# A change to a kernel

A Trainium2 kernel in Tile. Each change is traced through the code before it is run; then its result is given, and at the end why.

## The inputs

From the reference program:

~~~python
D_MODEL = 1024
BATCH = 1
SEQ = 1024
DEPTH = 1
N_MIXERS = 4
GROUP_WIDTH = D_MODEL // N_MIXERS
HEAD_DIM = 64
BLOCK = 128
N_META = 16
SWA_HEADS = GROUP_WIDTH // HEAD_DIM
SWA_KV_HEADS = SWA_HEADS // 2
SWA_GROUP = SWA_HEADS // SWA_KV_HEADS
SWA_WINDOW = 128
DIFF_HEADS = GROUP_WIDTH // HEAD_DIM
DIFF_V_DIM = HEAD_DIM
DIFF_QK_DIM = HEAD_DIM // 2
RWKV_HEADS = GROUP_WIDTH // HEAD_DIM
RWKV_HEAD_SIZE = HEAD_DIM
DECAY_LORA = 64
AAA_LORA = 64
GATE_LORA = 128
CONV_CH = GROUP_WIDTH
CONV_WIDTH = 31
CONV_NORM_GROUPS = 4
REL_BUCKETS = 32
REL_MAX_DIST = 128
N_EXPERTS = 16
N_EXPERT_GROUPS = 4
EXPERTS_PER_GROUP = N_EXPERTS // N_EXPERT_GROUPS
TOP_K = 2
EXPERT_FF = 512
ALPHA = (2 * DEPTH) ** 0.25
BETA = (8 * DEPTH) ** -0.25
SWA_IN = (SWA_HEADS + 2 * SWA_KV_HEADS) * HEAD_DIM
DIFF_IN = 2 * DIFF_HEADS * 2 * DIFF_QK_DIM + DIFF_HEADS * DIFF_V_DIM
RWKV_IN = 3 * GROUP_WIDTH + DECAY_LORA + AAA_LORA + GATE_LORA
CONV_IN = 2 * CONV_CH
NEG = -1e30
~~~

## The kernel

This version passes the check below. Parts that the changes do not touch are left out, as marked.

~~~python
import math
from contextlib import ExitStack
import numpy as np
import concourse.bass as bass
import concourse.tile as tile
from concourse import mybir
from concourse.bass import ds
F32 = mybir.dt.float32
F32R = mybir.dt.float32r
BF16 = mybir.dt.bfloat16
I32 = mybir.dt.int32
AF = mybir.ActivationFunctionType
# ... lines 13 to 16 left out
P = 128
D = 1024
KT = D // P
S = 1024
NB = S // P
M = 16
NT = S + M
C = 64
NCH = 17
PADF = NCH * C - NT
NTP = NCH * C
NE = 16
EO = [4 * g + e for e in range(4) for g in range(4)]
FF = 512
CAP = 1024
ALPHA = 2.0 ** 0.25
NEG = -1e30
LAM0 = 0.8 - 0.6 * math.exp(-0.3 * 0)
DEC = math.exp(-0.5)
CW = 31
NC_ = 12
RAWS = 8
START = 14
EARLY = 4
NQ = 2
FIRST = slice(0, 4 * NQ - 3, 4)
LATE = 1
NEW = 3
HEARLY = 3
PREL = ("DVE", "Pool") * 4
PRE = len(PREL)
BO = (4, 5, 6, 7, 0, 1, 2, 3)
LATER = 1.5
GROUPS = ((4, 5), (6, 7), (0, 1), (2, 3))
SPREAD = 56.0
RPOST = (9.6, 57)
# ... lines 53 to 61 stand in the diff
IXAT = 10
LATN = 0.2
TPA = 4
PRA = dict(p6=10, p0=11, p2=12, p4=13, e0=14, p1=15, p3=16, p5=17, e1=18, c0=19, c1=21, p7=23)
D1 = .25
D2 = .35
DEARLY = 4
POOLC = ()
CH3 = [(0, 400), (400, 384), (784, 256)]
ENGINES = [mybir.EngineType.PE, mybir.EngineType.DVE, mybir.EngineType.Activation, mybir.EngineType.Pool, mybir.EngineType.SP]
def _const_arrays():
    p = np.arange(P)
    ident = np.eye(P)
    bd = (p[:, None] // 64 == p[None, :] // 64).astype(float)
    tri = (p[:, None] < p[None, :]).astype(float)
    s, t = p[:, None] % 64, p[None, :] % 64
    gmask = np.where(p[None, :] < 64, s < t, s <= t).astype(float)
    tt, ss = p[:, None] % 64, np.arange(64)[None, :]
    lev = [((tt // b) % 2 == 1) & (ss // b == tt // b - 1) for b in (2, 4, 8, 16, 32)]
    lev0 = (tt % 2 == 0) & (ss == tt + 1)
    id64 = (tt == ss)
    key = np.broadcast_to(16.0 - np.arange(16), (P, 16))
    cols = [ident, key, bd, tri, gmask, lev0] + lev + [id64]
    c1 = np.concatenate([np.asarray(c, np.float32) for c in cols], axis=1)
    e = np.arange(384)
    dist = 255 - e
    n = np.maximum(dist, 0)
    lr = np.log(np.maximum(n, 1).astype(np.float32) / np.float32(16)) / np.float32(math.log(8.0))
    large = np.minimum(16 + (lr * 16).astype(np.int32), 31)
    bk = np.where(n < 16, n, large)
    oh = np.zeros((2, 33, 384), np.float32)
# ... lines 93 to 98 left out
class Slot:
    def __init__(self, ring):
        self.ring, self.users = ring, []
class Step:
    pass
class O:
    pass
class Steps:
    LAT = LATN
    def __init__(self, rings):
        self.bufs, self.taken, self.todo = rings, {r: [] for r in rings}, []
    def add(self, eng, cost, fn, deps=(), prio=0.0, take=(), use=()):
        s = Step()
        s.eng, s.cost, s.fn, s.prio, s.end = eng, cost, fn, prio, None
        s.deps = [d for d in deps if d is not None]
        s.take, s.n = list(take), len(self.todo)
        for r in list(take) + list(use):
            r.users.append(s)
        self.todo.append(s)
        return s
# ... lines 119 to 159 left out
        assert all(s.end is not None for s in self.todo)
# ... lines 161 to 163 left out
def build(tc, A, out, dbg=None, upto=99):
# ... lines 165 to 167 left out
    V, G, ACT, T, SY = nc.vector, nc.gpsimd, nc.scalar, nc.tensor, nc.sync
# ... lines 169 to 177 left out
    def bank(tag, bufs, name=None):
        return ps.tile([P, 512], F32, name=name or tag, tag=tag, bufs=bufs)
    c0_ = cp.tile([P, 144], F32, name="c0_")
    SY.dma_start(c0_, A["c_one"][:, 0:144])
    ident, key16 = c0_[:, 0:128], c0_[:, 128:144]
# ... lines 183 to 185 left out
    cq = su.enter_context(tc.tile_pool(name="consts2", bufs=1))
# ... lines 187 to 198 left out
    MXT = lambda k: MX[:, k] if k < 6 else CY[:, k - 6]
# ... lines 200 to 209 left out
    xp = st0.enter_context(tc.tile_pool(name="x", bufs=5))
# ... lines 211 to 215 left out
    sA = Steps(dict(tp=TPA, acc=8 - TPA, full=3, raw=2, wsp=2, uraw=2, ud=1, ab=1, st=5, **{f"sp{i}": 1 for i in range(6)}, **{f"u{i}": 1 for i in range(8)}))
    add = sA.add
    dve = lambda n: .06 + n / 960
    act = lambda n: .05 + n / 1200
    pol = lambda n: .05 + n * 2.25 / 1000
    apool = O()
# ... lines 222 to 273 left out
    def load_unit(cols, pr):
        w, sr, ss = O(), Slot("raw"), Slot("wsp")
# ... lines 276 to 281 left out
        def hi():
            w.h = wp.tile([P, KT, P], F32R, name="wh128", tag="wh128")
            w.l = wp.tile([P, KT, P], F32R, name="wl128", tag="wl128")
            ACT.activation(w.h, w.raw, AF.Copy)
        def lo():
            V.tensor_tensor(w.l, w.raw, w.h.bitcast(F32), op=ALU.subtract)
# ... lines 288 to 292 left out
    def block_x(j):
        n = M if j == 0 else P
        w, ss = O(), Slot("st")
# ... lines 296 to 298 left out
        def s1():
            w.st = xp.tile([P, 2, 6], F32, name="st")
            w.mv = xp.tile([P, 2], F32, name="mv")
            for q in range(2):
                V.bn_stats(w.st[:n, q], w.t[:n, q * 512:(q + 1) * 512])
            V.bn_aggr(w.mv[:n], w.st[:n])
        def s2():
            ACT.activation(stat[:n, j, 0:1], w.mv[:n, 1:2], AF.Sqrt, bias=eps5[:n])
        def s3():
            V.reciprocal(stat[:n, j, 0:1], stat[:n, j, 0:1])
            V.scalar_tensor_tensor(stat[:n, j, 1:2], w.mv[:n, 0:1], -1.0, stat[:n, j, 0:1], op0=ALU.mult, op1=ALU.mult)
        def s4():
            ACT.activation(w.t[:n], w.t[:n], AF.Identity, scale=stat[:n, j, 0:1], bias=stat[:n, j, 1:2])
# ... lines 312 to 314 left out
        a = add("ACT", .2, s2, [a], p, use=[ss])
        a = add("DVE", .25, s3, [a], p, use=[ss])
        w.done = add("ACT", act(1024), s4, [a], p)
# ... lines 318 to 328 left out
    for gi, js in enumerate((range(0, 4), range(4, 7), range(7, 9))):
        c0, wid = CH3[gi]
        for k in range(KT):
            def one(k=k, gi=gi, js=js, c0=c0, wid=wid):
                w, sl, sf = O(), Slot("tp"), Slot("full")
                def tr():
                    w.tp = bank("tp", TPA)
                    o = 0
                    for j in js:
                        t, m = x_ready[j].t, x_ready[j].n
                        T.transpose(w.tp[:, o:o + m], t[:m, k * P:(k + 1) * P], ident[:m, :m])
# ... lines 340 to 343 left out
                def h():
                    ACT.activation(hh[:, k, c0:c0 + wid], w.tp[:, :wid], AF.Identity, scale=g0[:, k:k + 1], bias=b0[:, k:k + 1])
                def l():
                    G.tensor_tensor(hl[:, k, c0:c0 + wid], w.full[:, :wid], hh[:, k, c0:c0 + wid].bitcast(F32), op=ALU.subtract)
# ... lines 348 to 352 left out
                ld_[gi, k] = add("Pool", pol(wid), l, [f, hd[gi, k]], p, use=[sf])
            one()
    xdone += ld_.values()
    SPARE = dict(u6=0, hc0=1, hc1=2, u7=3, w=1, a=2, wi=3, pc=4)
    CYF = CY.rearrange("p a b -> p (a b)")
    UNITS = dict(u0=0, u2=1, u4=2, kk=3, k2=3, nr=4, bon=4, pi=5, u1=6, u3=7, u5=1)
    def U(name):
        v = O()
# ... lines 361 to 368 left out
    def proj(w, pr, evac, late=False):
        out_ = []
        for ci, (c0, wid) in enumerate(CH3):
            v, sl, last = O(), Slot("acc"), None
# ... lines 373 to 376 left out
            for z in range(0, len(ks), step):
                def mm(v=v, z=z, c0=c0, wid=wid):
                    if z == 0:
                        v.acc = bank("acc", 8 - TPA)
                    for y, (k, kind) in enumerate(ks[z:z + step]):
                        for wt, x in (((w.h, hh), (w.l, hh)) if kind == 0 else ((w.h, hl),)):
                            T.matmul(v.acc[:, :wid], wt[:, k], x[:, k, c0:c0 + wid], start=(z + y == 0 and wt is w.h), stop=(z + y == len(ks) - 1))
                part = ks[z:z + step]
                n_ = sum(2 - kind for k, kind in part)
                last = add("PE", n_ * wid / 2400, mm, [(ld_ if kind else hd)[ci, k] for k, kind in part] + [w.hd, w.ld, last], pr + .01 * ci,
                           take=[sl] if z == 0 else [], use=[w.ss] + ([sl] if z else []))
            out_.append(evac(v, c0, wid, last, sl))
        return out_
    ut = {}
    def rwkv_proj(i, pr):
        w = units.pop(i) if i in units else load_unit([(R0 + i * P, P)], pr)
        r, e, u = O(), O(), U(f"u{i}")
        r.sl = Slot({TA[0]: "sp3", TA[1]: "sp4"}.get(i, "uraw"))
        sd = Slot("ud")
        def z0():
            r.t = spare[3 + TA.index(i)][:, :NT + 1] if i in TA[:2] else apool.up.tile([P, NT + 1], F32, name="uraw", bufs=2)
            G.memset(r.t[:, 0:1], 0.0)
        z_ = add("Pool", .05, z0, [] if i in TA[:2] else [apool.open], pr, take=[r.sl])
        def evac(v, c0, wid, last, sl):
            return add("ACT", act(wid), lambda: ACT.activation(r.t[:, 1 + c0:1 + c0 + wid], v.acc[:, :wid], AF.Copy), [last, z_], pr, use=[sl, r.sl])
        es = proj(w, pr, evac, i in TA[:2])
        def diff_():
            e.d = apool.up.tile([P, NT], F32, name="ud", bufs=1)
            G.tensor_tensor(e.d, r.t[:, 0:NT], r.t[:, 1:NT + 1], op=ALU.subtract)
            u.get()
            G.memset(u.t[:, :PADF], 0.0)
        def mix():
            V.scalar_tensor_tensor(u.t[:, PADF:], e.d, mu[:, i:i + 1], r.t[:, 1:NT + 1], op0=ALU.mult, op1=ALU.add)
        a = add("Pool", pol(NT), diff_, es + [apool.open], pr, take=[sd, u.sl], use=[r.sl])
        u.done = add("DVE", dve(NT), mix, [a, cb_], pr, use=[sd, u.sl, r.sl])
# ... lines 412 to 418 left out
    def rwkv_elem(ct, pr):
        wa, r, k, v = ut[6], ut[ct], ut[2 + ct], ut[4 + ct]
        w, a, wi, pc, pi, kk, nr, k2, bon = (U(n) for n in ("w", "a", "wi", "pc", "pi", "kk", "nr", "k2", "bon"))
        ab, sab = O(), Slot("ab")
# ... lines 423 to 425 left out
        E = el[ct] = O()
        def alloc(u, pad):
            def go():
                u.get()
                G.memset(u.t[:, :PADF], pad)
            return go
        w_ = add("Pool", .05, alloc(w, 1.0), after_("w"), pr, take=[w.sl])
        a_ = add("Pool", .05, alloc(a, 0.0), after_("a"), pr, take=[a.sl])
        wi_ = add("Pool", .05, alloc(wi, 1.0), after_("wi") + [units0], pr, take=[wi.sl])
        sg = {}
        for t, h0, b, z in ((w, 0, w0, w_), (a, 64, a0, a_)):
            sg[t] = []
            for c0, wid in CHN:
                sl, x = Slot("tp"), O()
                def mm(x=x, h0=h0, c0=c0, wid=wid):
                    x.acc = bank("tp", TPA)
                    T.matmul(x.acc[:, :wid], w2s[h0:h0 + 64, ct * P:(ct + 1) * P], wa.t[h0:h0 + 64, c0:c0 + wid], start=True, stop=True)
                def sig(x=x, t=t, b=b, c0=c0, wid=wid):
                    ACT.activation(t.t[:, c0:c0 + wid], x.acc[:, :wid], AF.Sigmoid, bias=b[:, ct:ct + 1])
                m_ = add("PE", wid * 4 / 2400, mm, [wa.ready, cb_, z], pr, take=[sl], use=used(wa))
                sg[t].append(add("ACT", act(wid), sig, [m_, z], pr, use=[sl] + used(t)))
        e1 = add("ACT", act(NT), lambda: ACT.activation(wi.t[:, PADF:], w.t[:, PADF:], AF.Exp, scale=DEC), sg[w] + sg[a] + [wi_], pr, use=used(w, wi))
        e2 = add("ACT", act(NT), lambda: ACT.activation(w.t[:, PADF:], w.t[:, PADF:], AF.Exp, scale=-DEC), [e1], pr, use=used(w))
# ... lines 449 to 459 left out
        s2 = add("DVE", dve(NTP) + .1, scan2, [e1] + d1last, pr, take=[pi.sl], use=used(wi))
        E.w = s1 = add("DVE", dve(NTP) + .2, scan1, [e2, s2, units0] + after_("pc"), pr, take=[pc.sl], use=used(w))
        def newton1():
            V.tensor_tensor(wi.t, pi.t, pc.t, op=ALU.mult)
        def newton2():
            V.scalar_tensor_tensor(pi.t, wi.t, 2.0, pi.t, op0=ALU.subtract, op1=ALU.mult)
        n1 = add("DVE", dve(NTP), newton1, [s1, s2], pr, use=used(pi, pc, wi))
        E.wi = n2 = add("DVE", dve(NTP), newton2, [n1], pr, use=used(pi, wi))
        def sq():
            kk.get()
            ACT.activation(kk.t, k.t, AF.Square, scale=kkv[:, ct:ct + 1])
        q_ = add("ACT", act(NTP), sq, [k.done, cb_] + after_("nk"), pr, take=[kk.sl], use=used(k))
        ns = []
        for z, (c0, wid) in enumerate(CHA):
            sl, x = Slot("tp"), O()
            def mm(x=x, c0=c0, wid=wid):
                x.acc = bank("tp", TPA)
                T.matmul(x.acc[:, :wid], bd, kk.t[:, c0:c0 + wid], start=True, stop=True)
            def mx_(x=x, c0=c0, wid=wid, z=z):
                if z == 0:
                    nr.get()
                V.tensor_scalar(nr.t[:, c0:c0 + wid], x.acc[:, :wid], 1e-24, None, op0=ALU.max)
            m_ = add("PE", wid * 4 / 2400, mm, [q_], pr, take=[sl], use=used(kk))
            ns.append(add("DVE", .15 + wid / 960, mx_, [m_] + ns[:1] + after_("bo"), pr, take=[nr.sl] if z == 0 else [], use=[sl] + (used(nr) if z else [])))
        l1 = add("ACT", act(NTP), lambda: ACT.activation(nr.t, nr.t, AF.Ln), ns, pr, use=used(nr))
        l2 = add("ACT", act(NTP), lambda: ACT.activation(nr.t, nr.t, AF.Exp, scale=-0.5), [l1], pr, use=used(nr))
# ... lines 486 to 494 left out
        def ar1():
            G.tensor_tensor(ab.t[:, :, 1, :], c3(r.t), c3(pc.t), op=ALU.mult)
        def ka_():
            G.tensor_tensor(k2.t, k2.t, a.t, op=ALU.mult)
# ... lines 499 to 502 left out
        def bk(h, own):
            q = slice(64 * h, 64 * h + 64)
# ... lines 505 to 507 left out
        E.pc = b1_ = add("Pool", pol(NTP), ar1, [b0_, r.done], pr, use=[sab] + used(r, pc))
        g1 = add("Pool", pol(NTP), ka_, [b0_] + sg[a], pr - .1, use=used(k2, a))
# ... lines 510 to 512 left out
        rk = add("Pool", pol(NTP), lambda: G.tensor_tensor(r.t, r.t, k.t, op=ALU.mult), [b1_, g3], pr, use=used(r, k))
        bo = []
        for q in range(2):
            sl, x = Slot("tp"), O()
            c0 = C + 512 * q
            def mm(x=x, c0=c0):
                x.acc = bank("tp", TPA)
                T.matmul(x.acc, bdr[:, ct], r.t[:, c0:c0 + 512], start=True, stop=True)
            def bm(x=x, c0=c0, q=q):
                if q == 0:
                    bon.get()
                V.tensor_tensor(bon.t[:, 512 * q:512 * q + 512], x.acc, v.t[:, c0:c0 + 512], op=ALU.mult)
            m_ = add("PE", .85, mm, [rk], pr, take=[sl], use=used(r))
# ... lines 526 to 531 left out
    def conv_proj(ct, pr):
        gs, hc = U("gs"), U(f"hc{ct}")
        prev = el[1]
        def ev1(v, c0, wid, last, sl):
            def go():
                if c0 == 0:
                    gs.get()
                ACT.activation(gs.t[:, c0:c0 + wid], v.acc[:, :wid], AF.Sigmoid)
            f = add("ACT", act(wid), go, [last] + gl[:1], pr, take=[gs.sl] if c0 == 0 else [], use=[sl] + ([gs.sl] if c0 else []))
# ... lines 541 to 546 left out
        def z0():
            hc.get()
            CV[ct] = hc.t
            G.memset(hc.t[:, :CW - 1], 0.0)
        z_ = add("Pool", .05, z0, [prev.w, prev.a, units0], pr, take=[hc.sl])
        def ev2(v, c0, wid, last, sl):
            return add("DVE", .15 + wid / 960, lambda: V.tensor_tensor(
                hc.t[:, CW - 1 + c0:CW - 1 + c0 + wid], v.acc[:, :wid], gs.t[:, c0:c0 + wid], op=ALU.mult), [last, z_] + es, pr + .5, use=[sl, gs.sl, hc.sl])
# ... lines 555 to 561 left out
    ls = cq.tile([P, 2], F32, name="ls")
    nlam = cq.tile([P, 1], F32, name="nlam")
    subg = cq.tile([P, 1], F32, name="subg")
    cnt = rp0.tile([P, NE], F32, name="cnt")
    table = dp.tile([NE * CAP, 2], I32, name="table")
# ... lines 567 to 585 left out
    def tb_neg():
# ... lines 587 to 590 left out
        V.tensor_reduce(ls, lp_, axis=AX.X, op=ALU.add)
        V.tensor_scalar(subg, subg, 1.0 - LAM0, None, op0=ALU.mult)
    def tb_lam():
        V.tensor_tensor(nlam, ls[:, 1:2], ls[:, 0:1], op=ALU.subtract)
        V.tensor_scalar(nlam, nlam, LAM0, None, op0=ALU.subtract)
    a = add("DVE", .7, tb_neg, [tl_], TB)
    lse = add("ACT", .2, lambda: ACT.activation(ls, ls, AF.Exp), [a], TB)
    add("DVE", .3, tb_lam, [lse], TB)
    tdone = []
    for w, (h0, h1) in enumerate(((0, 8), (8, 12))):
        def one(w=w, h0=h0, h1=h1):
            x, sl, sg = O(), Slot("tp"), Slot(f"sp{1 + w}")
            gb = spare[1 + w][:h1 - h0, :384]
            def mm():
                x.g = bank("tp", TPA)
                T.matmul(x.g[:h1 - h0, :384], relx[:, h0:h1], oh[:, w], start=True, stop=True)
            a = add("PE", .4, mm, [tl_], TB, take=[sl, sg], use=[scy])
            a = add("DVE", .5, lambda: V.tensor_scalar(gb, x.g[:h1 - h0, :384], -1.0, None, op0=ALU.mult), [a], TB, use=[sg, sl])
            tdone.append(add("SY", 4, lambda: SY.dma_start(skew[h0:h1], gb.unsqueeze(1).to_broadcast([h1 - h0, P, 384])), [a], TB, use=[sg]))
        one()
    def empty():
        G.memset(zt, 0)
        G.iota(zt[:, :, 0], pattern=[[1, P]], base=S, channel_multiplier=0)
# ... lines 614 to 662 left out
    bpl = st2.enter_context(tc.tile_pool(name="bias", bufs=1))
# ... lines 664 to 671 left out
    RINGS = dict(abv=3, gs=2, bz=2, X=3, Tt=2, um=2, lv=2, r=2, sp0=2, s1=3, pu=1, ca=1, cs=1, cp=1, cy=1,
# ... lines 673 to 675 left out
    st_ = Steps(RINGS)
# ... lines 677 to 693 left out
    pol = lambda n: .1 + n * 2.25 / 1000
    def project(cols, pr, evac):
        add = st_.add
# ... lines 697 to 713 left out
        for c0, wid in CH3:
            sa_ = Slot("acc")
            v = O()
            last = None
            for j in range(3):
# ... lines 719 to 724 left out
                last = add("PE", KT * wid / 2400, mm_, [h_, l_, last] if j == 2 else [h_, last], pr,
# ... lines 726 to 728 left out
    def qk_evac(i, scale):
        def go(v, sa_, last, c0, wid, pr):
            sh, sl = Slot("qhi"), Slot("qlo")
            def e1():
                v.hi = rt("qhi", [400], F32R)
                ACT.activation(v.hi[:, :wid], v.acc[:, :wid], AF.Copy, scale=scale)
            def e2():
                v.lo = rt("qlo", [400], F32R)
                V.scalar_tensor_tensor(v.lo[:, :wid], v.acc[:, :wid], scale, v.hi[:, :wid].bitcast(F32), op0=ALU.mult, op1=ALU.subtract)
            def e3():
                SY.dma_start(dqk[i, 0][:, c0:c0 + wid], v.hi[:, :wid].bitcast(F32))
                SY.dma_start(dqk[i, 1][:, c0:c0 + wid], v.lo[:, :wid].bitcast(F32))
            a = st_.add("ACT", act(wid), e1, [last], pr, take=[sh], use=[sa_])
            b = st_.add("DVE", dve(wid), e2, [a], pr, take=[sl], use=[sa_, sh])
            return [st_.add("SY", .2, e3, [b], pr, use=[sh, sl])]
        return go
    def v_evac(i):
        def go(v, sa_, last, c0, wid, pr):
            sh = Slot("qhi")
            def e1():
                v.hi = rt("qhi", [400], F32R).bitcast(F32)
                ACT.activation(v.hi[:, :wid], v.acc[:, :wid], AF.Copy)
            def e3():
                SY.dma_start(dvv[i][:, c0:c0 + wid], v.hi[:, :wid])
            a = st_.add("ACT", act(wid), e1, [last], pr, take=[sh], use=[sa_])
            return [st_.add("SY", .2, e3, [a], pr, use=[sh])]
        return go
    GR = [[0]] + [[c, c + 1] for c in range(1, NCH, 2)]
    def load_group(i, ring_dep=()):
# ... lines 758 to 760 left out
        o.slot = Slot("abv")
        def go():
            o.ab = rt("abv", [2, 2, 4, C])
            o.v = rp.tile([P, 2, 2, C], F32, name="vch", bufs=RINGS["abv"])
            for ct in range(2):
                SY.dma_start(o.ab[:, ct, :nc_], dab[ct][:, o.chunks[0]:o.chunks[0] + nc_])
                SY.dma_start(fl(o.v[:, ct, :nc_]), dv[ct][:, o.chunks[0] * C:(o.chunks[0] + nc_) * C])
        o.loaded = st_.add("SY", 3.5, go, after, prio=i, take=[o.slot])
        return o
    def prep(i):
# ... lines 771 to 776 left out
        add = st_.add
# ... lines 778 to 829 left out
        def mm(dst, lhs, rhs):
            for ct, ci, par in units:
                q, r, j = HALF[par], HALF[1 - par], idx(ct, ci)
                T.matmul(dst[q, j * C:(j + 1) * C], lhs(q, r, j, par), rhs(q, r, j, par), start=True, stop=True)
        sl_ = Slot("pu")
# ... lines 835 to 868 left out
    def chain(i):
        o = grp[i]
        add = st_.add
        p2 = lambda t: t.rearrange("p (a c) -> p a c", c=C)
        for ci, c in enumerate(o.chunks):
# ... lines 874 to 930 left out
            if c > 0:
                sy = Slot("cy")
# ... lines 933 to 941 left out
    class Norms:
        def __init__(self, eps, pr):
            self.eps, self.pr, self.logs, self.w = eps, pr, [], []
        def add(self, y, deps):
            add, pr = st_.add, self.pr
            w, s1_, s2_, w.s3 = O(), Slot("tp"), Slot("tp"), Slot("sq")
            w.y = y
            def a1():
                w.a = bank2("tp")
                T.matmul(w.a, bdm, y, start=True, stop=True)
            def a2():
                V.tensor_tensor(y, y, w.a, op=ALU.subtract)
            def a3():
                w.sq = rt("sq", [512])
                ACT.activation(w.sq, y, AF.Square)
            def a4():
                w.a = bank2("tp")
                T.matmul(w.a, bdm, w.sq, start=True, stop=True)
            def a5():
                ACT.activation(w.sq, w.a, AF.Ln, bias=self.eps)
            a = add("PE", .9, a1, deps, pr, take=[s1_])
            a = add("DVE", dve(512), a2, [a], pr, use=[s1_])
            a = add("ACT", act(512), a3, [a], pr, take=[w.s3])
            a = add("PE", .9, a4, [a], pr, take=[s2_], use=[w.s3])
            self.logs.append(add("ACT", act(512), a5, [a], pr, use=[s2_, w.s3]))
            self.w.append(w)
            return w
        def finish(self, extra=()):
            add, pr = st_.add, self.pr
            last = None
            for w in self.w:
# ... lines 973 to 976 left out
                last = add("ACT", act(512), a6, self.logs + list(extra) + [last], pr, use=[w.s3])
                w.out = add("DVE", dve(512), a7, [last], pr, use=[w.s3])
            return last
    def conv(ct, nm):
        hc, y = CV[ct], CY[:, ct]
        last = None
        for j in range(CW):
# ... lines 984 to 988 left out
            last = st_.add("DVE", 1.13, tap, [last], 50 + ct)
        return [nm.add(y[:, 512 * q:512 * q + 512], [last]) for q in range(2)]
    def conv_silu(ct, q, w, last):
        y, add = w.y, st_.add
# ... lines 993 to 1002 left out
        add = st_.add
# ... lines 1004 to 1049 left out
    def values(i, pr, deps):
# ... lines 1051 to 1056 left out
        for j0 in (0, 4, 8):
            j1 = min(j0 + 4, 9)
# ... lines 1059 to 1061 left out
            def t1(v=v, j0=j0, j1=j1):
# ... lines 1063 to 1075 left out
    def load_qk(s, deps):
# ... lines 1077 to 1080 left out
        def go():
            t = qkb[s] = [at_(f"qk{z}", [NT], F32R) for z in range(4)]
            if s < 2:
                r = 64 * s
                for w in range(2):
                    ld(t[w], 2, w, r, 64, [[0, 2]])
                    ld(t[2 + w], w, 0, r, 64, [[WS, 2]])
            else:
                hp_, hh_ = divmod(s - 2, 2)
                for c in range(2):
                    r = 64 * hh_ + 32 * c
                    for z in range(2):
                        ld(t[c][64 * z:64 * z + 64], 3 + hp_, 0, r, 32, [[WS, 2]])
                        ld(t[2 + c][64 * z:64 * z + 64], 5 + hp_, z, r, 32, [[0, 2]])
# ... lines 1095 to 1110 left out
    def swa(kv, i, pr, tabs, vals):
        w = O()
        add = st_.add
# ... lines 1114 to 1144 left out
        def t1():
# ... lines 1146 to 1183 left out
    def diff(h, i, pr, tabs, vals):
        w = O()
        add = st_.add
# ... lines 1187 to 1262 left out
        last = []
        for b0 in range(0, len(blocks), 4):
# ... lines 1265 to 1268 left out
            def t1(v=v, bl=bl, b0=b0):
# ... lines 1270 to 1302 left out
    def finish(k, qs, pr, nm=None):
        add = st_.add
# ... lines 1305 to 1324 left out
        for q in qs:
            sl, v = Slot("tp"), O()
            def b1(v=v, q=q):
                v.tb = bank2("tp")
                for j in range(4):
                    T.transpose(v.tb[:, j * P:(j + 1) * P], ob[k][:, 4 * q + j], ident)
            def b2(v=v, q=q):
                ACT.activation(MX[:, k, 512 * q:512 * q + 512], v.tb, AF.Copy, scale=1.0 if k < 2 else subg[:, 0:1])
            a = add("PE", .45, b1, deps, pr, take=[sl], use=[obs[k]])
            ready[k, q].append(add("ACT", act(512), b2, [a], pr, use=[sl]))
    after = [st_.add("W", START, lambda: None)]
# ... lines 1336 to 1343 left out
    for ct in range(2):
        nm = Norms(eps5, 6)
        cw_ = conv(ct, nm)
        last = nm.finish()
        for q, w in enumerate(cw_):
            conv_silu(ct, q, w, last)
    sw = [st_.add("SY", 0, switch, sp_, 0)]
    load_qk(0, sw)
    tabs = [st_.add("SY", 6, tables, after, 30)]
    tabs = [st_.add("DVE", 1.6, far_bias, tabs, 5)]
# ... lines 1354 to 1369 left out
    for q in range(2):
# ... lines 1371 to 1377 left out
        gx = O()
# ... lines 1379 to 1382 left out
    slot_r, slot_h, raw = [MXT(k) for k in range(RAWS)], [], {}
    free_r = list(slot_r)
    def load_raw(i):
        if i >= NE * NC_:
            return
        e, c = divmod(i, NC_)
# ... lines 1389 to 1396 left out
    def high(i):
        ACT.activation(slot_h[i % HLS][0], raw[i], AF.Copy)
    def low(i, eng):
        h, l = slot_h[i % HLS]
        eng.tensor_tensor(l, raw[i], h.bitcast(F32), op=ALU.subtract)
        free_r.append(raw.pop(i))
    so = ExitStack()
    T3 = O()
    KO = (0, 1, 6, 7, 2, 4, 5, 3)
    EARLYW = 3
    rb, ebase = [rp0.tile([P, NE], F32, name=n) for n in ("rb", "ebase")]
    slots = rp0.tile([P, NB, 2], I32, name="slots")
# ... lines 1409 to 1412 left out
    def free_rwkv():
        srw.close()
        T3.a = so.enter_context(tc.tile_pool(name="wouta", bufs=1, reuse_waits="tile"))
# ... lines 1416 to 1424 left out
        T3.rw = T3.a.tile([P, KT, NE], F32, name="rw")
# ... lines 1426 to 1429 left out
    def free_scores():
        spy.close()
        T3.ps = spy.enter_context(tc.tile_pool(name="psz", bufs=1, space=PSUM))
    def free_att():
        st3.close()
        mw = ctx.enter_context(tc.tile_pool(name="moew", bufs=1, side="right"))
        T3.b = so.enter_context(tc.tile_pool(name="woutb", bufs=2))
        weights(mw, KO[EARLYW:])
        slot_h.extend([mw.tile([P, D], F32R, name=f"wf{n}{i}") for n in "hl"] for i in range(NEW))
        slot_h.extend((T3.wh[k], T3.wl[k]) for k in KO[EARLYW:])
# ... lines 1440 to 1449 left out
    add = st_.add
# ... lines 1451 to 1453 left out
    def consts3():
# ... lines 1455 to 1460 left out
        G.iota(T3.iota, pattern=[[1, P]], base=0, channel_multiplier=0, allow_small_or_imprecise_dtypes=True)
        G.iota(tok2[:, :, 0], pattern=[[0, NB]], base=0, channel_multiplier=1, allow_small_or_imprecise_dtypes=True)
        G.iota(tok2[:, :, 1], pattern=[[P, NB]], base=0, channel_multiplier=0, allow_small_or_imprecise_dtypes=True)
        G.iota(T3.tokid, pattern=[[P, NB]], base=0, channel_multiplier=1)
# ... lines 1465 to 1470 left out
    def wo_chunk(n, k):
        w, sl = O(), Slot("wor")
# ... lines 1473 to 1476 left out
        def h():
            ACT.activation(T3.wh[k], w.r, AF.Copy)
        def g():
            (V if n % 2 else G).tensor_tensor(T3.wl[k], w.r, T3.wh[k].bitcast(F32), op=ALU.subtract)
        a = arrive(add("SY", 1.5, l, [dep], pr, take=[sl]))
        a = add("ACT", act(D), h, [a], pr, use=[sl])
        b = add("DVE" if n % 2 else "Pool", dve(D) if n % 2 else pol(D), g, [a], pr, use=[sl])
        return a, b
    def out_block(n_, b):
        s = slice(P * b, P * b + P)
        w, sz, sm_ = O(), Slot("z"), Slot("m")
# ... lines 1488 to 1491 left out
        def xn():
            ACT.activation(w.z, w.z, AF.Identity, scale=stat[:, b + 1, 0:1], bias=stat[:, b + 1, 1:2])
        def mul(eng, t, op):
            def go():
                (V if eng == "DVE" else G).tensor_tensor(w.z, w.z, t(), op=op)
            return go
        a = add("SY", 1.5, l, [fr] if n_ < 2 else [fa] + [x[1] for x in wod.values()], pr - 1.5 + (0 if n_ < 2 else 1), take=[sz])
        inorder("zl", a)
        a = arrive(a)
        a = add("ACT", act(D), xn, [a], pr, use=[sz])
        for t, dep, op in ((lambda: T3.g0r, cd["g0r"], ALU.mult), (lambda: T3.b0r, cd["b0r"], ALU.add)):
            a = add("Pool", pol(D), mul("Pool", t, op), [a, dep], pr, use=[sz])
        h0 = a
        def mh():
            w.mh, w.ml = ring("m", T3.m)
            for k0, k1, src in ((0, 6, MX[:, :, s]), (6, 8, CY[:, :, s])):
                ACT.activation(w.mh[:, k0:k1], src, AF.Copy)
        def ml():
            for k0, k1, src in ((0, 6, MX[:, :, s]), (6, 8, CY[:, :, s])):
                V.tensor_tensor(w.ml[:, k0:k1], src, w.mh[:, k0:k1].bitcast(F32), op=ALU.subtract)
# ... lines 1512 to 1516 left out
        accs = [(O(), Slot("oacc")) for n in range(2)]
        last = [None, None]
        for i, k in enumerate(KO):
            for n in range(2):
# ... lines 1521 to 1527 left out
                last[n] = add("PE", .645, mm_, [hm, lm, wod[k][0], wod[k][1], last[n], fs], p_, take=[sl] if i == 0 else [],
                              use=[sm_] + ([sl] if i else []))
        wdone.extend(last)
        for n in range(2):
            v, sl = accs[n]
            def za(v=v, n=n):
                if n == 0:
                    w.st = T3.b.tile([P, 2, 6], F32, name="st", bufs=3)
                w_ = slice(512 * n, 512 * n + 512)
                V.scalar_tensor_tensor(w.z[:, w_], v.o, 1.0 / ALPHA, w.z[:, w_], op0=ALU.mult, op1=ALU.add)
                V.bn_stats(w.st[:, n], w.z[:, w_])
            zd.append(add("DVE", 2 * dve(512), za, [last[n], h0] + zd, pr, use=[sl, sz]))
        def s1():
            w.mv, w.rs = o2("mv", 2), o2("rs", 1)
            V.bn_aggr(w.mv, w.st)
        def s2():
            ACT.activation(w.rs, w.mv[:, 1:2], AF.Sqrt, bias=T3.epsa)
        def s3():
            V.scalar_tensor_tensor(w.z, w.z, w.mv[:, 0:1], T3.g1r, op0=ALU.subtract, op1=ALU.mult)
        def s4(q):
            if q == 0:
                V.reciprocal(w.rs, w.rs)
            w_ = slice(512 * q, 512 * q + 512)
            V.scalar_tensor_tensor(w.z[:, w_], w.z[:, w_], w.rs[:, 0:1], T3.b1r[:, w_], op0=ALU.mult, op1=ALU.add)
        a = add("DVE", .2, s1, zd, pr)
        c = add("ACT", 1.6, s2, [a], pr)
        a = add("DVE", dve(D), s3, [a, cd["g1r"]], pr, use=[sz])
        a = hz = add("DVE", dve(512) + .2, lambda: s4(0), [a, c, cd["b1r"]], pr, use=[sz])
        a = add("DVE", dve(512), lambda: s4(1), [a], pr, use=[sz])
# ... lines 1557 to 1562 left out
        add("SY", 2.5, sp_, [a], pr, use=[sz])
        sh = Slot("hT")
        ev = []
        for q in range(2):
            sl, v = Slot("tp"), O()
            def t1(v=v, q=q):
# ... lines 1569 to 1571 left out
                for k in range(4):
                    T.transpose(v.tb[:, k * P:(k + 1) * P], w.z[:, (4 * q + k) * P:(4 * q + k + 1) * P], ident)
            def t2(v=v, q=q):
                ACT.activation(w.hT[:, 4 * q:4 * q + 4].rearrange("p a b -> p (a b)"), v.tb, AF.Copy)
            t_ = add("PE", .43, t1, [(hz, a)[q]], pr, take=[sl] + ([sh] if q == 0 else []), use=[sz] + ([sh] if q else []))
# ... lines 1577 to 1580 left out
        def r1(q):
            if r == q == 0:
                g.rl = ring("rw", rwb)
            for k in range(4 * q, 4 * q + 4):
                T.matmul(g.rl[:, NE * r:NE * r + NE], w.hT[:, k], T3.rw[:, k], start=(k == 0), stop=(k == KT - 1))
# ... lines 1586 to 1590 left out
    def route(g, pr):
# ... lines 1592 to 1596 left out
        def r2():
            g.sc = t("sc", [2, NE])[:, :n]
            ACT.activation(g.sc.rearrange("p a b -> p (a b)"), g.rl[:, :n * NE], AF.Sigmoid)
# ... lines 1600 to 1606 left out
        def r3():
            bi = g.bi = t("bi", [2, NE])[:, :n]
            V.tensor_tensor(bi, g.sc, all_(rb, NE), op=ALU.add)
# ... lines 1610 to 1618 left out
            V.tensor_scalar(flat, flat, 1.0, 1e30, op0=ALU.subtract, op1=ALU.mult)
            V.tensor_tensor(b4, b4, flat.unsqueeze(2).to_broadcast([P, 4 * n, 4]), op=ALU.add)
        def r3b():
            g.ohs = [t(f"ohs{j}", [2, NE])[:, :n] for j in range(2)]
            best(g.bi, g.ohs[0])
            V.scalar_tensor_tensor(g.bi, g.ohs[0], -3e30, g.bi, op0=ALU.mult, op1=ALU.add)
        def r3c():
            best(g.bi, g.ohs[1])
            g.selb = t("selb", [2, NE], BF16)[:, :n]
            V.tensor_tensor(g.selb, g.ohs[0], g.ohs[1], op=ALU.add)
        def r4():
            g.pp = ring("rw", rwb)
            for c in range(n + 1):
                for q in range(min(c + 1, n)):
                    T.matmul(g.pp[:, c * NE:c * NE + NE], T3.trib if q == c else T3.oneb, g.selb[:, q], start=(q == 0), stop=(q == min(c, n - 1)))
        def r5():
            g.tw = t("tw", [2, NE])[:, :n]
# ... lines 1636 to 1642 left out
            V.reciprocal(gm, gm)
# ... lines 1644 to 1647 left out
        def r5c():
            g.base = T3.b.tile([P, NQ], F32, name="base", bufs=2)
            V.tensor_tensor(g.base, cnt[:, FIRST], ebase[:, FIRST], op=ALU.subtract)
        def r6():
            V.tensor_tensor(g.rel, g.pp[:, 0:n * NE].rearrange("p (a b) -> p a b", b=NE)[:, :, FIRST], all_(g.base, NQ), op=ALU.add)
# ... lines 1653 to 1656 left out
        def r6b():
            pos, sf = t("pos", [2, NE])[:, :n], t("sf", [2, 2])[:, :n]
            V.tensor_tensor(pos, g.pp[:, 0:n * NE].rearrange("p (a b) -> p a b", b=NE), all_(cnt, NE), op=ALU.add)
            V.tensor_tensor(cnt, cnt, g.pp[:, n * NE:n * NE + NE], op=ALU.add)
# ... lines 1661 to 1664 left out
        def r7(q, j):
            G.indirect_dma_start(out=table, out_offset=bass.IndirectOffsetOnAxis(ap=slots[:, b0 + q, j:j + 1], axis=0),
# ... lines 1667 to 1690 left out
        for q in range(n):
            for j in range(2):
                if g.late:
                    late.append((r7, q, j))
                else:
                    add("Pool", 2.7, lambda q=q, j=j: r7(q, j), [c, cntd[-1]], pr)
    grp_of = {}
    for bs in GROUPS:
        g_ = O()
# ... lines 1700 to 1703 left out
    cd = dict(g0r=ld(lambda: T3.g0r, bcast(A["ln0_g"]), -.8, fr), b0r=ld(lambda: T3.b0r, bcast(A["ln0_b"]), -.75, fr),
# ... lines 1705 to 1712 left out
    for i, eng in enumerate(PREL):
        a = add("ACT", act(D), lambda i=i: high(i), (wdone if i >= NEW else []) + [raws[i]] + (sgd[-1:] if i >= HEARLY else []), SB + 20 + i)
        a = add(eng, dve(D) if eng == "DVE" else pol(D), lambda i=i, eng=eng: low(i, V if eng == "DVE" else G), [a] + ((ixd if i >= DEARLY else lnd)[-1:] if eng == "DVE" else []), SB + 20 + i)
        add("SY", 1.5, lambda i=i: load_raw(i + RAWS), [a], SB + 20 + i)
    est_ = st_.run()
# ... lines 1718 to 1728 left out
    cnti = rp0.tile([1, NE], I32, name="cnti")
    V.tensor_tensor(cnti, cnt[0:1], ebase[0:1], op=ALU.subtract)
    sm = ExitStack()
    mp = sm.enter_context(tc.tile_pool(name="moe", bufs=1, reuse_waits="tile"))
    slot_h += [[mp.tile([P, D], F32R, name=f"w{n}{i}") for n in "hl"] for i in range(len(slot_h), HLS)]
    ahead = PRE
    def split_to(i):
        nonlocal ahead
        while ahead < min(i, NE * NC_):
            high(ahead)
            low(ahead, G if ahead % NC_ in POOLC and ahead >= NC_ else V)
            load_raw(ahead + RAWS)
            ahead += 1
    def piece(i):
        return slot_h[i % HLS]
    xge = mp.tile([P, D], F32, name="xge")
    ixe = mp.tile([P, S // P, 2], I32, name="ixe")
    def gather(ix, xg=None):
        if xg is None:
            xg = mp.tile([P, D], F32, name="xg", bufs=2)
        G.indirect_dma_start(out=xg, out_offset=None, in_=dh1, in_offset=bass.IndirectOffsetOnAxis(ap=ix[:, 0:1], axis=0))
        return xg
    def transposed(src, n, dst, tag="tp", bufs=2):
        for q in range(0, n, 4):
            m = min(4, n - q)
            tb = bank(tag, bufs)
            for k in range(m):
                T.transpose(tb[:, k * P:(k + 1) * P], src[:, (q + k) * P:(q + k + 1) * P], ident)
            s = slice(q * P, (q + m) * P)
            ACT.activation(dst[:, 0, s], tb[:, :m * P], AF.Copy)
            V.tensor_tensor(dst[:, 1, s], tb[:, :m * P], dst[:, 0, s].bitcast(F32), op=ALU.subtract)
    def prep(xg, xt=None):
        if xt is None:
            xt = mp.tile([P, 2, D], F32R, name="xt", bufs=2)
        transposed(xg, KT, xt, "acc", 3)
        return xt
    def first(e, xt, half, a, cs):
        w = [piece(e * NC_ + 4 * half + c) for c in range(4)]
# ... lines 1767 to 1775 left out
    def second(e, at, o, ks, ns):
        w = {k: piece(e * NC_ + 8 + k) for k in ks}
# ... lines 1778 to 1780 left out
    def scatter(ix, y):
        G.indirect_dma_start(out=acc_, out_offset=bass.IndirectOffsetOnAxis(ap=ix[:, 0:1], axis=0), in_=y, in_offset=None,
                             compute_op=ALU.add)
    def block(e, xt, ix, upto_, hook, hook2, tag=""):
        act = mp.tile([P, FF], F32, name="act", tag="act")
        at = mp.tile([P, 2, FF], F32R, name="at", tag="at")
        y = mp.tile([P, D], F32, name="y", tag="y" + tag)
        upto_(9)
        a0, a1 = bank("acc", 3) if tag else bank("m0", 1), bank("acc", 3)
# ... lines 1790 to 1798 left out
        o = [bank("rw", 2) for _ in range(2)]
# ... lines 1800 to 1804 left out
        upto_(HLS)
        gate = ix.bitcast(F32)[:, 1:2]
        for n in range(2):
# ... lines 1808 to 1810 left out
            if n == 0:
                ACT.activation(y[:, 0:512], o[0], AF.Copy, scale=gate)
# ... lines 1813 to 1820 left out
    def extra(e, j, ix):
        if j >= S // P:
            return
        with tc.If(counts[EO[e]] > j * P, label=f"more{e}_{j}"):
            if e in (0, NE - 1) and j == 1:
                nxt()
            ix1 = ixe[:, j]
            if j + 1 < S // P:
                G.dma_start(ix1, table[EO[e] * CAP + (j + 1) * P:EO[e] * CAP + (j + 2) * P])
                gather(ix1, xge)
            y = block(e, xte, ix, lambda n: None, lambda: foretell(e, j + 1), nxt, "e")
            if e < NE - 1:
# ... lines 1833 to 1840 left out
    ixs = mp.tile([P, 2, NE, 2], I32, name="ixs")
    def load_ixs():
        for j in range(2):
            SY.dma_start(ixs[:, j], table.rearrange("(e q p) o -> q p e o", e=NE, p=P)[j], allow_slow_non_contiguous=True)
    counts = [nc.values_load(cnti[0:1, e:e + 1], min_val=0, max_val=S) for e in range(NE)]
    G.memset(xge, 0.0)
    xte = mp.tile([P, 2, D], F32R, name="xte")
    xts = {0: prep(xgs[0])}
    def more(e):
        if e == 0:
            load_ixs()
        with tc.If(counts[EO[e]] > P):
            gather(ixs[:, 1, EO[e]], xge)
        if e + 2 < NE:
            xgs.append(gather(ixs[:, 0, EO[e + 2]]))
    for e in range(NE - 1):
        def hook():
            xts[e + 1] = prep(xgs[e + 1])
            foretell(e, 1)
        def upto_(n):
            split_to(e * NC_ + n)
            if e == 0 and n == IXAT:
                more(e)
        if e:
            more(e)
        if e == NE // 2:
            g2r = mp.tile([P, D], F32, name="g2r")
            SY.dma_start(g2r, bcast(A["ln2_g"][0]))
        if e == NE - 2:
            b2r = mp.tile([P, D], F32, name="xg", bufs=2)
            SY.dma_start(b2r, bcast(A["ln2_b"][0]))
        ix = ixs[:, 0, EO[e]]
        y = block(e, xts[e], ix, upto_, hook, nxt if e else lambda: None)
        scatter(ix, y)
        extra(e, 1, ixs[:, 1, EO[e]])
    more(NE - 1)
    foretell(NE - 1, 1)
    V.memset(eps5, 1e-5 / ALPHA ** 2)
    e, ix = NE - 1, ixs[:, 0, EO[NE - 1]]
    gate = ix.bitcast(F32)[:, 1:2]
# ... lines 1881 to 1887 stand in the diff
    pol = lambda n: .1 + n * 2.25 / 1000
    def put_rows(ix, y):
        G.indirect_dma_start(out=out, out_offset=bass.IndirectOffsetOnAxis(ap=ix[:, 0:1], axis=0), in_=y, in_offset=None)
    def root(j0, j1):
        ACT.activation(rs[:, j0:j1], mv[:, j0:j1, 1], AF.Sqrt, bias=eps5)
    def late(ix, y):
        st = mp.tile([P, 2, 6], F32, name="st2", bufs=2)
        gather_rows(ix, xge)
        V.tensor_tensor(y, y, xge, op=ALU.add)
        for q in range(2):
            V.bn_stats(st[:, q], y[:, q * 512:(q + 1) * 512])
        V.bn_aggr(mv[:, NB], st)
        root(NB, NB + 1)
        V.reciprocal(rs[:, NB:], rs[:, NB:])
        V.scalar_tensor_tensor(y, y, mv[:, NB, 0:1], g2r, op0=ALU.subtract, op1=ALU.mult)
        V.scalar_tensor_tensor(y, y, rs[:, NB:], b2r, op0=ALU.mult, op1=ALU.add)
        put_rows(ix, y)
    def gather_rows(ix, x):
        G.indirect_dma_start(out=x, out_offset=None, in_=acc_, in_offset=bass.IndirectOffsetOnAxis(ap=ix[:, 0:1], axis=0))
    gr = add("Pool", 1.1, lambda: gather_rows(ix, xa), [add("W1", 3, lambda: None)])
    hs, ls = {}, {}
    for i in range(ahead, NE * NC_):
        eng = "Pool" if i % NC_ in LATEP else "DVE"
        hs[i] = add("ACT", act_(D), lambda i=i: high(i), (), -30 + .01 * i)
        ls[i] = add(eng, dve(D) if eng == "DVE" else pol(D), lambda i=i, eng=eng: low(i, V if eng == "DVE" else G), [hs[i]], -30 + .01 * i)
        if i + RAWS < NE * NC_:
            add("SY", 1.5, lambda i=i: load_raw(i + RAWS), [ls[i]], 0)
    hl_ = lambda *c: [x for k in c for x in (hs.get(e * NC_ + k), ls.get(e * NC_ + k))]
    B = O()
    B.act = mp.tile([P, FF], F32, name="act", tag="act")
    B.at = mp.tile([P, 2, FF], F32R, name="at", tag="at")
    B.y = mp.tile([P, D], F32, name="y", tag="y")
    xt = xts[e]
    B.a = [bank("m0", 1), bank("acc", 3)]
    B.o = [bank("rw", 2), bank("rw", 2)]
    last = None
    sl_ = []
    for half in range(2):
        for cs in ((0, 1), (2, 3)):
            last = add("PE", 2.6, lambda half=half, cs=cs: first(e, xt, half, B.a[half], cs), hl_(*[4 * half + c for c in cs]) + [last], -20)
        h = slice(256 * half, 256 * half + 256)
        a = add("ACT", .35, lambda h=h, half=half: ACT.activation(B.act[:, h], B.a[half][:, 0:256], AF.Silu), [last], -20)
        sl_.append(a)
        a = add("DVE", .35, lambda h=h, half=half: V.tensor_tensor(B.act[:, h], B.act[:, h], B.a[half][:, 256:512], op=ALU.mult), [a], -20)
        v = O()
        def t1(v=v, half=half):
            v.tb = bank("tp", 2)
            for k in range(2):
                T.transpose(v.tb[:, k * P:(k + 1) * P], B.act[:, 256 * half + k * P:256 * half + (k + 1) * P], ident)
        a = add("PE", .22, t1, [a], -20)
        a = add("ACT", .3, lambda v=v, h=h: ACT.activation(B.at[:, 0, h], v.tb[:, :256], AF.Copy), [a], -20)
        v.d = add("DVE", .35, lambda v=v, h=h: V.tensor_tensor(B.at[:, 1, h], v.tb[:, :256], B.at[:, 0, h].bitcast(F32), op=ALU.subtract), [a], -20)
        B.__dict__[f"t{half}"] = v.d
    sd = add("PE", 1.3, lambda: second(e, B.at, B.o, (0,), (0, 1)), [B.t0, last] + hl_(8))
    sd = add("PE", 1.3, lambda: second(e, B.at, B.o, (1,), (0, 1)), [B.t0, sd] + hl_(9))
    zs = []
    for n in range(2):
        sd = add("PE", 1.3, lambda n=n: second(e, B.at, B.o, (2, 3), (n,)), [B.t1, sd] + hl_(10, 11))
        def z_(n=n):
            if n == 0:
                B.st = mp.tile([P, 2, 6], F32, name="st2", bufs=2)
            w_ = slice(512 * n, 512 * n + 512)
            V.scalar_tensor_tensor(B.y[:, w_], B.o[n], gate, xa[:, w_], op0=ALU.mult, op1=ALU.add)
            V.bn_stats(B.st[:, n], B.y[:, w_])
        if n == 0:
            zst = Slot("st")
        zs.append(add("DVE", 1.25, z_, [sd, gr] + zs, -5, take=[zst] if n == 0 else [], use=[zst] if n else []))
    a = add("DVE", .2, lambda: V.bn_aggr(mv[:, NB], B.st), [zs[-1]], -5, use=[zst])
    c = add("ACT", .3, lambda: root(NB, NB + 1), [a] + sl_, -5)
    a = add("DVE", dve(D), lambda: V.scalar_tensor_tensor(B.y, B.y, mv[:, NB, 0:1], g2r, op0=ALU.subtract, op1=ALU.mult), [a], -5)
    c = add("DVE", .15, lambda: V.reciprocal(rs[:, NB:], rs[:, NB:]), [c], -5)
    yd_ = add("DVE", dve(D), lambda: V.scalar_tensor_tensor(B.y, B.y, rs[:, NB:], b2r, op0=ALU.mult, op1=ALU.add), [a, c], -5)
    stored, sq_, w2 = [], {}, {}
    def ln2(b, dep):
        w, ss = O(), Slot("st")
        s = slice(P * b, P * b + P)
        w2[b] = w
        def l():
            w.h = free_r.pop(0)
            SY.dma_start(w.h, acc_[s])
        def s1():
            st = mp.tile([P, 2, 6], F32, name="st2", bufs=2)
            for q in range(2):
                V.bn_stats(st[:, q], w.h[:, q * 512:(q + 1) * 512])
            V.bn_aggr(mv[:, b], st)
        a = add("SY", 1.46, l, [dep, w0], b)
        a = add(f"W{b + 2}", 2, lambda: None, [a])
        if b not in ACTST:
            w.s = add("DVE", 1.5, s1, [a], b, take=[ss])
            return
        def s2():
            w.t = mp.tile([P, D], F32, name="y", tag="ye")
            ACT.activation(w.t, w.h, AF.Identity, accum_out=mv[:, b, 0:1])
        def s3():
            V.tensor_scalar(mv[:, b, 0:1], mv[:, b, 0:1], -1.0 / D, None, op0=ALU.mult)
        def s4():
            ACT.activation(w.t, w.h, AF.Square, bias=mv[:, b, 0:1], accum_out=mv[:, b, 1:2])
        def s5():
            V.tensor_scalar(mv[:, b, 0:1], mv[:, b, 0:1], -1.0, None, op0=ALU.mult)
            V.tensor_scalar(mv[:, b, 1:2], mv[:, b, 1:2], 1.0 / D, None, op0=ALU.mult)
        a = add("ACT", 1.2, s2, [a] + sl_, b)
# ... lines 1989 to 2008 stand in the diff
        ln2(b, ls[NE * NC_ - RAWS + b])
    for bs in LNG:
        fin(bs)
    add("Pool", 1.1, lambda: put_rows(ix, B.y), [yd_] + stored, 50)
    st_.run()
    extra(e, 1, ixs[:, 1, EO[e]])
    sm.close()
    pctx.close()
    ctx.close()
_INS = ['x', 'meta', 'ln0_g', 'ln0_b', 'w_in', 'swa_sinks', 'rel_bias', 'diff_lq1', 'diff_lk1', 'diff_lq2', 'diff_lk2',
        'diff_subln_g', 'rwkv_mu', 'rwkv_w0', 'rwkv_w2', 'rwkv_a0', 'rwkv_a2', 'rwkv_g2', 'rwkv_kk', 'rwkv_ka', 'rwkv_rk',
        'rwkv_lnx_g', 'rwkv_lnx_b', 'conv_w', 'conv_b', 'conv_gn_g', 'conv_gn_b', 'w_out', 'ln1_g', 'ln1_b',
        'router_w', 'router_b', 'exp_w1', 'exp_w3', 'exp_w2', 'ln2_g', 'ln2_b']
def kernel(**inputs):
    import concourse.bacc as bacc
    from concourse.bass_utils import run_bass_kernel_spmd
    nc = bacc.Bacc("TRN2", target_bir_lowering=False, num_devices=1)
    arrays, args = {}, {}
    feed = [(n, np.ascontiguousarray(inputs[n])) for n in _INS] + [("c_one", C1), ("c_oh", OH)]
    for name, a in feed:
        arrays[f"in_{name}_dram"] = a
        args[name] = nc.dram_tensor(f"in_{name}_dram", a.shape, mybir.dt.from_np(a.dtype), kind="ExternalInput").ap()
    out = nc.dram_tensor("out_0_dram", (S + P, D), F32, kind="ExternalOutput").ap()
    with tile.TileContext(nc) as tc:
        build(tc, args, out)
    r = run_bass_kernel_spmd(nc, [arrays], core_ids=[0])
    return np.asarray(r.results[0]["out_0_dram"])[:S].reshape(1, S, D)
~~~

## The check

Each version is built for the chip and then run in the instruction-level simulator with its race detector on. The run must end, and the outputs must be finite and agree with the reference within bounds. A version can fail by a data race, a semaphore race, a deadlock, NaN or inf, wrong values, a read of memory that it has not written, or a refusal by the build. The simulator fills memory that was never written with NaN and refuses most reads of bytes that still belong to an earlier tile. Tile gives a tile its slot at its first write; tiles of one tag take their slots in the order in which the code first writes them, while other ready work may be reordered; a deadlock over slots is found when the kernel is built.

## Change 1, to the kernel above

~~~diff
--- before.py
+++ after.py
@@ -53,9 +53,8 @@
 UP, DOWN = range(NB), range(NB - 1, -1, -1)
 ORDER = ([x for i in UP for x in ((0, 0, i), (1, 0, i))], [x for i in UP for x in ((0, 1, i), (1, 1, i))],
          [x for i in DOWN for x in ((1, 2, i), (1, 3, i))])
-LN2 = ("PP", "PD", "DD", "PD", "PD", "DD", "PD", "DD")
 LATEP = ()
-ACTST = (2, 4)
+ACTST = (2, 4, 6)
 LNW = 8
 LNG = ((0, 1), (2, 3, 4), (5, 6, 7))
 HLS = 15
@@ -1881,7 +1880,7 @@
     xa = mp.tile([P, D], F32, name="xg", bufs=2)
     mv = mp.tile([P, NB + 1, 2], F32, name="mv2")
     rs = mp.tile([P, NB + 1], F32, name="rs2")
-    st_ = Steps(dict(st=2))
+    st_ = Steps(dict(st=2, dg=4, pz=2))
     add = st_.add
     dve = lambda n: .08 + n / 960
     act_ = lambda n: .2 + n / 1250
@@ -1989,20 +1988,34 @@
         a = add("DVE", .1, s3, [a], b - 3)
         a = add("ACT", 1.2, s4, [a], b)
         w.s = add("DVE", .2, s5, [a], b - 3)
+    (b2x, sel), dgs = slot_h[HLS - 3], [x for y in slot_h[HLS - 2:] for x in y]
+    def rows2():
+        ACT.activation(b2x[0:33], b2r[0:33], AF.Copy)
+        V.tensor_tensor(b2x[32:33], b2r[32:33], b2x[32:33].bitcast(F32), op=ALU.subtract)
+        V.memset(sel[0:33, 0:P].bitcast(F32), 0.0)
+        V.memset(sel[0:1, 0:P].bitcast(F32), 1.0)
+        V.memset(sel[32:33, 0:P].bitcast(F32), 1.0)
+    rw2 = add("DVE", 3.0, rows2, [ls[NE * NC_ - 1]], -4)
     def fin(bs):
         j0, j1 = bs[0], bs[-1] + 1
         a = add("ACT", .3, lambda: root(j0, j1), [w2[b].s for b in bs] + sl_, j0)
-        def rc():
-            V.reciprocal(rs[:, j0:j1], rs[:, j0:j1])
-            V.scalar_tensor_tensor(mv[:, j0:j1, 1], mv[:, j0:j1, 0], -1.0, rs[:, j0:j1], op0=ALU.mult, op1=ALU.mult)
-        r = add("DVE", .4, rc, [a], j0 - 3)
+        r = add("DVE", .15, lambda: V.reciprocal(rs[:, j0:j1], rs[:, j0:j1]), [a], j0 - 3)
         for b in bs:
-            w = w2[b]
-            a = add("ACT", 1.13, lambda w=w, b=b: ACT.activation(w.h, w.h, AF.Identity, scale=rs[:, b:b + 1], bias=mv[:, b, 1:2]), [r], b)
-            for k, t, op in zip(LN2[b], (g2r, b2r), (ALU.mult, ALU.add)):
-                def go(k=k, t=t, op=op, w=w):
-                    (V if k == "D" else G).tensor_tensor(w.h, w.h, t, op=op)
-                a = add("DVE" if k == "D" else "Pool", dve(D) if k == "D" else pol(D), go, [a], b - 3)
+            w, dg, sd = w2[b], O(), Slot("dg")
+            c = add("DVE", dve(D), lambda w=w, b=b: V.scalar_tensor_tensor(w.h, w.h, mv[:, b, 0:1], g2r, op0=ALU.subtract, op1=ALU.mult), [w.s], b)
+            def diag(b=b, dg=dg):
+                dg.t = dgs[b % len(dgs)][:, 0:P].bitcast(F32)
+                ACT.activation(dg.t, ident, AF.Copy, scale=rs[:, b:b + 1])
+            d = add("ACT", .3, diag, [r], b, take=[sd])
+            for n in range(2):
+                v, sz = O(), Slot("pz")
+                h = slice(512 * n, 512 * n + 512)
+                def mm(w=w, v=v, dg=dg, h=h):
+                    v.o = bank("acc", 3)
+                    T.matmul(v.o, dg.t, w.h[:, h], start=True, stop=False)
+                    T.matmul(v.o, sel[0:33, 0:P], b2x[0:33, h], start=False, stop=True)
+                a = add("PE", 1.2, mm, [c, d, rw2, last], b, take=[sz], use=[sd])
+                a = add("ACT", act_(512), lambda w=w, v=v, h=h: ACT.activation(w.h[:, h], v.o, AF.Copy), [a], b, use=[sz])
             stored.append(add("SY", 1.46, lambda b=b, w=w: SY.dma_start(out[P * b:P * b + P], w.h), [a], b))
     w0 = add("W0", LNW, lambda: None)
     for b in range(NB):
~~~

### Trace

1. The hunks in order.
 - Constants: `LN2` is deleted and `ACTST` becomes `(2, 4, 6)`.
 - `Steps(dict(st=2, dg=4, pz=2))` adds two scheduling rings.
 - `b2x, sel` name the two tiles of `slot_h[12]`, and `dgs` the four tiles of `slot_h[13]` and `slot_h[14]`. `rows2` writes `b2x[0:33]` and `sel[0:33, 0:128]`.
 - `rc` loses its write of `mv[..., 1]` and becomes a plain reciprocal.
 - Per block, the ACT Identity and two elementwise steps are replaced by one DVE step `(h - mean) * g2r`, a diagonal of `rs`, two matmuls into an `acc` bank per half, and an ACT copy back into `w.h`.

2. `LN2`. Its only printed reader was `zip(LN2[b], ...)`, which goes with it.

3. `ACTST` with 6. For block 6, `s2` writes `w.t` under tag `ye`, which has one buffer. Could `s2(4)` come before `s4(2)`, or `s2(6)` before `s4(4)`, so that the later tile needs a slot whose release hangs on a later ACT instruction? Loads cost 1.46 each from about 8 us, plus `W{b + 2}` of 2: block 2 is ready near 14.4, block 4 near 17.3, block 6 near 20.2. The chain 1.2 + .1 + 1.2 plus latencies fits in 2.9 only narrowly. If the order slips, `s4` of the earlier block is ready work that Tile may move ahead, and it does not depend on the later tile. The closing is good but not absolute. The mean has the right sign: `s3` gives -mean and `s5` negates it. `s5` also scales the variance by 1/D, so column 0 is the mean for all eight blocks.

4. Are slots 12 to 14 free? The last expert owns pieces 180 to 191; 180 % 15 = 0, so slots 0 to 11. Slots 12, 13, 14 held 177, 178, 179, expert 14's pieces 9, 10, 11. Their last readers are `second` for expert 14 and its `extra`, both written earlier, and Tile orders the overwrite after those reads. The final `extra(15, ...)` uses pieces 180 to 191 and misses these slots. `upto_(HLS)` for e = 14 splits to 183, so the loop `range(ahead, 192)` covers 183 to 191 in slots 3 to 11. `ls[191]` exists.
 `slot_h` has 3 + 5 entries, then 7 from `mp`, 15 in all; indices 12 to 14 lie in `mp`, open until `sm.close()`.

5. `rows2`. `ACT.activation(b2x[0:33], b2r[0:33], AF.Copy)` writes the rounded bias to rows 0 to 32. The DVE subtraction then makes row 32 the remainder; both inputs start at partition 32, one quadrant, which satisfies the VectorE rule in the Trainium skill's page "VectorE: DVE Perf Modes". `sel` rows 0 to 32 are zeroed, then rows 0 and 32 set to 1. Every row the matmul reads is written; rows 1 to 31 of `b2x` hold finite bias times 0. The sum is high + low of the same broadcast row, hence b2.
 `b2r` is loaded at e = 14; its `xg` buffer is the one before `xa`'s, and no printed later tile takes that tag, so it holds.

6. Dtypes. `sel` is an F32R tile filled by a memset through `.bitcast(F32)`, then read as F32R. Might the build want an F32R producer? The passing code stores `dqk` from `v.hi[:, :wid].bitcast(F32)` and loads it back into the F32R tiles `qk{z}`, so F32R operands not produced by a rounding compute instruction already reach matmuls. That involves DMA rather than memset, and the Trainium skill does not say; 1.0 and 0.0 are exact in any case. This remains the main build uncertainty.
 `dg.t` is an F32 view written and read as F32, against `w.h` in F32: a pairing like `T.matmul(w.a, bdm, y, ...)`. Contraction over 33 rows matches the `oh` matmul. The moving width of 512 fp32 fills exactly one bank.

7. Accumulation. The first matmul has `start=True`, the second `start=False`; both write 128 partitions by 512 columns of one bank, back to back on PE. By the Trainium skill's PSUM page, the first clears the bits of that bank and the second adds. Off-diagonal products are 0 times finite. The result is rs[p] * (h - mean) * g2 + b2, as before the change.

8. PSUM banks. `acc` has 3 buffers. `B.a[1]` is one and `pz=2` bounds the others to two. Could the third `v.o` need `B.a[1]`'s slot before its last reader is written? Its readers are the Silu and the product at priority -20. Every `mm` needs `last` and `d`; `d` needs `r`, which needs `root`, which needs both of `sl_`. The product is ready on DVE at the Silu's end, before `r`, and has the lower priority number. So it is emitted before any `mm`. No new tag, and no SBUF tile, is added.

9. The diagonals. `dgs[b % 4]` with ring `dg=4`: blocks 0, 1 take 0, 1; then 2, 3, 0; then 1, 2, 3. Block 4 reuses tile 0, so block 0's matmuls must be emitted first. If the ring releases in taking order, that holds; the scheduling lines of `Steps` are left out. Block 0 has a lower priority number, an earlier load and two groups' lead, so by the time group (2, 3, 4) gets its root, block 0's matmuls are due. The same applies to 5 after 1, 6 after 2 and 7 after 3. A group order 5 to 7 before 2 to 4 would break the mapping, but loads run in b order and block 7 arrives last.

10. In-place writes. `c` waits on `w.s`, so the statistics are taken before `w.h` changes. The copy of half 0 writes columns 0 to 511 while the second matmul pair reads 512 to 1023: disjoint.
 The store depends on `[a]`, the copy of half 1 only. Could it be emitted before the copy of half 0? Both copies are on ACT with equal priority, and the half 0 pair runs 1.2 us earlier on PE, so its copy is ready first and emitted first. Tile then orders the store after both writes.

11. Removed waits. `mv[:, j, 1]` is no longer overwritten by `rc`; its remaining reader in `fin` is `root`. `late` in the final `extra` reads `g2r`, `b2r` and `mv[:, NB]`, none changed here. `put_rows` still waits on `stored`.

12. Weighing. No certain fault was met. The riskiest new access is the diagonal tile reuse, closed by `take=[sd]`, `use=[sd]` and the order of `LNG`. The memset into `sel` for an F32R matmul stands second, as a possible build refusal. The forecast is that the version passes.

Verdict before the run: it passes the check (chance of passing: 70 in 100).

### Result

The version deadlocked.

~~~text
DeadlockException: Deadlock detected!
Tile y_25109 (needed by I-25110, InstActivation from kernel.py::1979) is waiting for a slot of tag 'ye' of pool 'moe' (bufs=1); all of that tag's slots are held by y_25097.
If the tiles on a line above must be live at the same time, raise bufs= for their tag or give some of them another tag.
  line 2045, in kernel: with tile.TileContext(nc) as tc:
~~~

## Why change 1 failed

Another version passed the same check. Against the failing version:

~~~diff
--- before.py
+++ after.py
@@ -1880,7 +1880,7 @@
     xa = mp.tile([P, D], F32, name="xg", bufs=2)
     mv = mp.tile([P, NB + 1, 2], F32, name="mv2")
     rs = mp.tile([P, NB + 1], F32, name="rs2")
-    st_ = Steps(dict(st=2, dg=4, pz=2))
+    st_ = Steps(dict(st=2, dg=4, pz=2, ye=1))
     add = st_.add
     dve = lambda n: .08 + n / 960
     act_ = lambda n: .2 + n / 1250
@@ -1984,11 +1984,12 @@
         def s5():
             V.tensor_scalar(mv[:, b, 0:1], mv[:, b, 0:1], -1.0, None, op0=ALU.mult)
             V.tensor_scalar(mv[:, b, 1:2], mv[:, b, 1:2], 1.0 / D, None, op0=ALU.mult)
-        a = add("ACT", 1.2, s2, [a] + sl_, b)
+        sy = Slot("ye")
+        a = add("ACT", 1.2, s2, [a] + sl_, b, take=[sy])
         a = add("DVE", .1, s3, [a], b - 3)
-        a = add("ACT", 1.2, s4, [a], b)
+        a = add("ACT", 1.2, s4, [a], b, use=[sy])
         w.s = add("DVE", .2, s5, [a], b - 3)
-    (b2x, sel), dgs = slot_h[HLS - 3], [x for y in slot_h[HLS - 2:] for x in y]
+    b2x, sel = slot_h[HLS - 1]
     def rows2():
         ACT.activation(b2x[0:33], b2r[0:33], AF.Copy)
         V.tensor_tensor(b2x[32:33], b2r[32:33], b2x[32:33].bitcast(F32), op=ALU.subtract)
@@ -2004,9 +2005,9 @@
             w, dg, sd = w2[b], O(), Slot("dg")
             c = add("DVE", dve(D), lambda w=w, b=b: V.scalar_tensor_tensor(w.h, w.h, mv[:, b, 0:1], g2r, op0=ALU.subtract, op1=ALU.mult), [w.s], b)
             def diag(b=b, dg=dg):
-                dg.t = dgs[b % len(dgs)][:, 0:P].bitcast(F32)
+                dg.t = B.act[:, P * (b % 4):P * (b % 4) + P]
                 ACT.activation(dg.t, ident, AF.Copy, scale=rs[:, b:b + 1])
-            d = add("ACT", .3, diag, [r], b, take=[sd])
+            d = add("ACT", .3, diag, [r, B.t1], b, take=[sd])
             for n in range(2):
                 v, sz = O(), Slot("pz")
                 h = slice(512 * n, 512 * n + 512)
@@ -2014,7 +2015,7 @@
                     v.o = bank("acc", 3)
                     T.matmul(v.o, dg.t, w.h[:, h], start=True, stop=False)
                     T.matmul(v.o, sel[0:33, 0:P], b2x[0:33, h], start=False, stop=True)
-                a = add("PE", 1.2, mm, [c, d, rw2, last], b, take=[sz], use=[sd])
+                a = add("PE", 1.2, mm, [c, d, rw2, B.t1], b, take=[sz], use=[sd])
                 a = add("ACT", act_(512), lambda w=w, v=v, h=h: ACT.activation(w.h[:, h], v.o, AF.Copy), [a], b, use=[sz])
             stored.append(add("SY", 1.46, lambda b=b, w=w: SY.dma_start(out[P * b:P * b + P], w.h), [a], b))
     w0 = add("W0", LNW, lambda: None)
~~~

The tag `ye` has one slot, and `s2` takes it with `w.t = mp.tile([P, D], F32, name="y", tag="ye")`. `s4` of the same block writes `w.t` again. Between them stands `s3`, a DVE step. In the failing version nothing in `Steps` ties a later block's `s2` to the earlier block's `s4`. `ACTST = (2, 4, 6)` adds a third taker.

Loads take 1.46 each, so blocks two apart become ready about 2.92 apart. From `s2` to the start of `s4` the estimate is 1.2, a latency of .2, `s3` at .1 and another .2, or 1.7. If DVE has just begun an `s1` of 1.5, that becomes 3.2. ACT can then be handed the later `s2` first, and it is written before the earlier `s4`. The later tile waits for a slot that `y_25097` still holds, as the message says.

The pair is not named; 4 and 6 are likely, since 6 is new. Why Tile did not advance the earlier `s4` is not printed. The deciding rule, one live `ye` tile for one slot, comes from the message and the code.

`ye=1`, `sy = Slot("ye")`, `take=[sy]` and `use=[sy]` put each `s2` behind the previous `s4`. That cures the order. It does not silence a check. The other changed lines move the diagonals, `b2x` and `sel` to other tiles and add waits on `B.t1`; none of them names `ye`.

On a chip. The build stops while the instructions are being ordered, so no program exists and nothing reaches a chip.

The trace in hindsight. Step 3 reached the right place and closed it wrongly. It asked whether `s2(6)` could come before `s4(4)`, then answered that the earlier `s4` "is ready work that Tile may move ahead". That was assumed; the message shows the slot still held.

Its margin was also miscounted. It added 1.2 + .1 + 1.2 with unspecified latencies and left out the DVE queue, where `s1` costs 1.5, `c` costs `dve(D)`, about 1.15, and a begun step presumably runs to its end. Priority `b - 3` on `s3` cannot help against a step already begun.

The printed contrast was available: `st`, `dg` and `pz` each have a `Slot`, while `ye` has none in the failing version. With `ACTST = (2, 4)` the passing kernel had no such tie either; what kept the two apart there is not printed, presumably the emitted order.

Step 9's concern about four diagonals is not what the message names, and the build stopped before any run could test it; the passing version keeps `b % 4` and `dg=4`, on `B.act`. Its "two groups' lead" is miscounted: in `LNG` the group of block 4 directly follows the group of block 0, a lead of one. Step 8's closing claim that no SBUF tile is added is false as well: with 6 in `ACTST`, `s2` makes a third tile of tag `ye`. Step 12 then left `ye` out of its ranking.

To carry over. When a change adds a user of a one-buffer tag in a list-scheduled section, check that a ring or dependency places each new tile's first write after the previous tile's last use. Cost estimates and possible reordering by Tile are not such a tie.
